# A change to a kernel

A Trainium2 kernel in Tile. Each change is traced through the code before it is run; then its result is given, and at the end why.

## The inputs

From the reference program:

~~~python
D_MODEL = 1024
BATCH = 1
SEQ = 256
DEPTH = 1
GRID_W = 64
CTX_LEN = 256
ATT_HEADS = 8
ATT_KV_HEADS = 2
ATT_GROUP = ATT_HEADS // ATT_KV_HEADS
ATT_HEAD_DIM = 64
ATT_WIDTH = ATT_HEADS * ATT_HEAD_DIM
ATT_KV_WIDTH = ATT_KV_HEADS * ATT_HEAD_DIM
WINDOW = 128
BLOCK = 128
ROPE_BASE = 10000.0
HG_WIDTH = D_MODEL // 2
HG_EXPAND = 128
HG_HEADS = HG_WIDTH // HG_EXPAND
CHUNK = 64
D_FF = 2816
N_MOD = 9
IN_WIDTH = ATT_WIDTH + 2 * ATT_KV_WIDTH + 5 * HG_WIDTH + 2 * D_MODEL
EPS = 1e-6
NEG_INF = -1e30
DEPTH_2 = 2
N_AB_LAYERS = (DEPTH_2 + 1) // 2
N_C_LAYERS = DEPTH_2 // 2
RW_HEADS = 8
RW_HEAD_DIM = 64
RW_DIM = RW_HEADS * RW_HEAD_DIM
DECAY_LORA = 64
ICLR_LORA = 64
GATE_LORA = 128
RW_COLS = 3 * RW_DIM + 2 * DECAY_LORA + 2 * ICLR_LORA + GATE_LORA
RW_SPLITS = (RW_DIM, 2 * RW_DIM, 3 * RW_DIM, 3 * RW_DIM + DECAY_LORA, 3 * RW_DIM + 2 * DECAY_LORA,
             3 * RW_DIM + 2 * DECAY_LORA + ICLR_LORA, 3 * RW_DIM + 2 * DECAY_LORA + 2 * ICLR_LORA)
def setup_inputs(seed=0):
    out = dict(first_inputs(seed))
    for name, value in second_inputs(seed + 1).items():
        if name != "x":
            out[name + "_2"] = value
    return out
def setup_inputs(seed=0):
    import zlib
    import numpy as np
    out = dict(_drawn_inputs(seed))
    spreads = {}
    factors = {'norm_pre': 3.459,
     'norm_post': 3.553,
     'attn_sink': 8.0,
     'hgrn_lb_bwd': 2.862,
     'hgrn_norm': 7.136,
     'norm1_g_2': 2.855,
     'rw_w2_2': 3.354,
     'rw_ln_w_2': 3.634,
     'rw_ln_b_2': 3.663,
     'mla_g_qa_2': 6.811,
     'mla_g_kva_2': 3.649,
     'mla_g_q_2': 8.0,
     'mla_g_k_2': 8.0,
     'gqa_g_q_2': 6.496,
     'gqa_g_k_2': 8.0}
    for name, (base, spread) in spreads.items():
        noise = np.random.default_rng([zlib.crc32(name.encode()), seed]).standard_normal(out[name].shape)
        drawn = base * np.exp(spread * noise) if base else spread * noise
        out[name] = jnp.asarray(drawn.astype(out[name].dtype))
    for name, factor in factors.items():
        out[name] = (out[name] * factor).astype(out[name].dtype)
    return out
~~~

## The kernel

This version passes the check below. Parts that the changes do not touch are left out, as marked.

~~~python
import contextlib
import itertools
import math
import numpy as np
import concourse.bass as bass
import concourse.tile as tile
from concourse import mybir
F32 = mybir.dt.float32
BF16 = mybir.dt.bfloat16
F32R = mybir.dt.float32r
I32 = mybir.dt.int32
U32 = mybir.dt.uint32
# ... lines 13 to 25 left out
def _consts():
    i = np.arange(128)
    s, t = i[:, None], i[None, :]
    same = (s // 64) == (t // 64)
    m = {}
    m["ident"] = (s == t)
    m["ui"] = s <= t
    m["li"] = s >= t
    m["ones"] = np.ones((128, 128))
    m["us"] = s < t
    m["ls"] = s > t
    m["cif"] = (same & (s <= t)) * LDEC
    m["cib"] = (same & (s >= t)) * LDEC
    m["bo"] = same
    m["cen"] = (s == t) - same / 64.0
    p, q = s % 64, t % 64
    m["scf"] = np.where(t < 64, p < q, p <= q)
    m["scb"] = np.where(t < 64, p > q, p >= q)
    m["win0"] = np.where(t > s, -1e30, 0.0)
    m["win1"] = np.where(t < s, -1e30, 0.0)
    m["iota"] = np.broadcast_to(t, (128, 128))
    names = [n for n in m if n not in _MIX]
    mix = np.stack([np.asarray(m[n], np.float32) for n in _MIX])
    tri = np.stack([np.asarray(m[n], np.float32) for n in names])
    a, b = i[:, None] % 64, np.arange(64)[None, :]
    lv = []
    for d in range(2):
        row, col = (a, b) if d == 0 else (b, a)
        m = [(row // (2 * h) == col // (2 * h)) & (row % (2 * h) >= h) & (col % (2 * h) < h) for h in (1, 2, 4, 8, 16, 32)]
        lv += [z | (a == b) if h else z for h, z in enumerate(m)]
    for d in range(2):
        lv += [(b > a if d == 0 else b < a) & ~lv[6 * (1 - d)]] + [~lv[6 * (1 - d) + l] | (a == b) for l in range(1, 6)]
    lv = np.stack([np.asarray(x, np.float32) for x in lv], 1)
    hl = []
    for d in range(2):
        for h in (64, 32, 16, 8, 4, 2, 1):
            x, y = (t, s) if d == 0 else (s, t)
            hl.append((x // (2 * h) == y // (2 * h)) & (x % (2 * h) >= h) & (y % (2 * h) < h))
        hl.append(s == t)
    hl = np.stack([np.asarray(x, np.float32) for x in hl], 1)
    tok = np.arange(T)
    rows = []
    for half in (16, 8):
        fr = (np.float32(10000.0) ** (-np.arange(half, dtype=np.float32) / np.float32(half))).astype(np.float32)
        c_, s_ = [], []
        for pos in (tok // 64, tok % 64):
            ang = pos.astype(np.float32)[:, None] * fr[None, :]
            c, sn = np.cos(ang).astype(np.float32), np.sin(ang).astype(np.float32)
            c_ += [c, c]
            s_ += [-sn, sn]
        rows += [np.concatenate(c_, 1), np.concatenate(s_, 1)]
    cs = np.concatenate(rows, 1).astype(np.float32)
    e = np.arange(16)
    small = np.concatenate([16.0 - e, np.tile([4.0, 3.0, 2.0, 1.0], 1), np.zeros(12)]).astype(np.float32)
    small = np.broadcast_to(small, (128, 32)).copy()
    return names, {"k_tri": tri, "k_mix": mix, "k_lv": np.ascontiguousarray(lv, np.float32),
                   "k_hl": np.ascontiguousarray(hl, np.float32), "k_cs": cs, "k_small": small}
def _rep(ap, n, offset, cols):
    return bass.AP(tensor=ap.tensor, offset=ap.offset + offset, ap=[[0, n], [1, cols]])
class _HT:
    def __init__(self, net, nk, ntok, name, t=None):
        self.per = 1024 // ntok
        self.tiles = [[(t or net.t)(min(self.per, nk - k), ntok, dt=F32R, name=f"{name}_{z}") for k in range(0, nk, self.per)]
                      for z in "hl"]
    def part(self, z, k, c0, n):
        return self.tiles[z][k // self.per][:, k % self.per, c0:c0 + n]
    def pair(self, k, c0, n):
        return self.part(0, k, c0, n), self.part(1, k, c0, n)
    def both(self, k, nk, c0, n):
        a = k % self.per
        return [self.tiles[z][k // self.per][:, a:a + nk, c0:c0 + n] for z in (0, 1)]
class _Cat:
    def __init__(self, *parts):
        self.k = [(h, k) for h, nk in zip(parts[::2], parts[1::2]) for k in range(nk)]
    def pair(self, k, c0, n):
        h, k = self.k[k]
        return h.pair(k, c0, n)
class _Net:
    def __init__(self, tc, io, dbg=None):
        self.tc, self.nc, self.io, self.dbg = tc, tc.nc, io, dbg or {}
        self.slots = None
        self.fill = self.wx = None
        self.wn = {"raw": 0, "hi": 0}
    def pool(self, name, bufs=1, **kw):
        return self.tc.tile_pool(name=name, bufs=bufs, **kw)
# ... lines 111 to 118 stand in the diff
        while True:
            before, self.slots = self.slots, slots
            done = next(steps, self) is self
            self.slots = before
            if done:
                return
            yield
    def t(self, *shape, dt=F32, name="t"):
# ... lines 127 to 134 stand in the diff
    def rows(self, name):
        return [self.t(1024, name=f"{name}{i}") for i in range(2)]
    def acc(self, name="acc"):
        return self.ps.tile([128, 512], F32, name=name, tag="acc", bufs=4)
    def sm(self, name="sm"):
        return self.ps.tile([128, 512], F32, name=name, tag="sm", bufs=4)
    def dram(self, shape, dt, name):
        return self.tc.dram_tile(shape, dt, name=name)
    def dma(self, out, in_):
        return self.nc.sync.dma_start(out=out, in_=in_)
    def mm(self, out, lhsT, rhs, start=True, stop=True):
        self.nc.tensor.matmul(out, lhsT=lhsT, rhs=rhs, start=start, stop=stop)
    def mm3(self, out, l, r, start, stop):
        mm = self.nc.tensor.matmul
        mm(out, lhsT=l[0], rhs=r[0], start=start, stop=False)
        mm(out, lhsT=l[0], rhs=r[1], start=False, stop=False)
        mm(out, lhsT=l[1], rhs=r[0], start=False, stop=stop)
    def tr(self, out, in_):
        self.nc.tensor.transpose(out, in_, self.ident[:in_.shape[0], :in_.shape[0]])
    def act(self, out, in_, f=AF.Copy, **kw):
        self.nc.scalar.activation(out, in_, f, **kw)
    def cp(self, out, in_):
        self.nc.vector.tensor_copy(out=out, in_=in_)
    def tt(self, out, a, b, op, e=None):
        (e or self.nc.vector).tensor_tensor(out=out, in0=a, in1=b, op=op)
    def ts(self, out, a, s1, s2, op0, op1=None, e=None):
        kw = dict(op1=op1) if op1 is not None else {}
        (e or self.nc.vector).tensor_scalar(out=out, in0=a, scalar1=s1, scalar2=s2, op0=op0, **kw)
    def stt(self, out, a, s, b, op0, op1, **kw):
        self.nc.vector.scalar_tensor_tensor(out=out, in0=a, scalar=s, in1=b, op0=op0, op1=op1, **kw)
    def red(self, out, in_, op=OP.add):
        self.nc.vector.tensor_reduce(out=out, in_=in_, axis=AX.X, op=op)
    def split(self, parts, src, e=None):
        self.act(parts[0], src)
        self.tt(parts[1], src, parts[0], OP.subtract, e)
    def rsqrt(self, ss, n, eps):
        m = ss.shape[1]
        t, r = self.t(m, name="rs_t"), self.t(m, name="rs_r")
        self.ts(t, ss, 1.0 / n, eps, OP.mult, OP.add)
        self.tt(r, t, self.mhalf[:, :m], OP.pow, e=self.nc.gpsimd)
        return r
    def row_rms(self, x, n, eps=EPS):
        ss = self.t(1, name="rms_ss")
        self.act(self.junk[:, :n], x, AF.Square, accum_out=ss)
        return self.rsqrt(ss, n, eps)
    def diag(self, r):
        dg = self.t(128, name="diag")
        self.ts(dg, self.ident, r, None, OP.mult)
        return dg
    def w_pool(self, n, extra):
        self.wn[n] += 1
        base = WBUFS[n]
        if self.wx is None or self.wn[n] % (base + extra) < base:
            return self.wp, base
        return self.wx, extra
    def w_raw(self, a, b):
        p, n = self.w_pool("raw", 3)
        return p.tile([128, a, b], F32, name="w_raw", tag="w_raw", bufs=n)
    def w_split(self, raw, e=None):
        p, n = self.w_pool("hi", 1)
        parts = [p.tile([128, *raw.shape[1:]], F32R, name=f"w_{z}", tag=f"w_{z}", bufs=n) for z in ("hi", "lo")]
        self.split(parts, raw, e)
        return parts
    def w(self, ap, a, b, e=None):
        raw = self.w_raw(a, b)
        self.dma(raw, ap.rearrange("(k p) f -> p k f", p=128))
        return self.w_split(raw, e)
    def w_by(self, w, e):
        return lambda k0, kn, c0, n: self.w(w[k0 * 128:(k0 + kn) * 128, c0:c0 + n], kn, n, e)
    def w_cat(self, wg, wu):
        def load(k0, kn, c0, n):
            raw = self.w_raw(kn, 512)
            for i, w in enumerate((wg, wu)):
                self.dma(raw[:, :, i * 256:(i + 1) * 256], w[k0 * 128:(k0 + kn) * 128, :].rearrange("(k p) f -> p k f", p=128))
            return self.w_split(raw)
        return load
    def dump(self, name, ap):
        if name in self.dbg:
            self.dma(self.dbg[name], ap)
    def setup(self, es):
        nc, io = self.nc, self.io
        c = self.cpool = es.enter_context(self.pool("cpool"))
        self.ps = es.enter_context(self.pool("ps", space=PSUM))
        self.wp = es.enter_context(self.pool("wp"))
        self.small = es.enter_context(self.pool("small", reuse_waits="tile"))
# ... lines 220 to 240 left out
        with self.phase("setup"):
# ... lines 242 to 251 left out
            self.vcol = {}
            for n in ("c", "c_ctx", "c_2", "c_ctx_2", "norm_pre", "norm1_g_2", "norm2_g_2"):
                ap = io[n]
                cnt = int(np.prod(ap.tensor.shape)) // 128
                self.dma(vr[r:r + cnt, :], bass.AP(tensor=ap.tensor, offset=ap.offset, ap=[[128, cnt], [1, 128]]))
                self.vcol[n] = r
                r += cnt
            sv = self.t(128, name="sv")
            self.cp(sv, vr)
            self.act(sv[0:32, :], vr[0:32, :], AF.Silu)
            p = self.sm()
            self.tr(p[:, :128], sv)
            self.cp(self.vT, p[:, :128])
    @contextlib.contextmanager
    def modulating(self):
        with self.pool("adp", side="right") as self.adp:
            self.biasr = self.adp.tile([128, 512], F32, name="biasr")
            self.nc.gpsimd.memset(self.biasr, 0.0)
            self.aT = [self.adp.tile([128, 8, 32], F32, name=f"aT{i}") for i in range(2)]
            for i, a in enumerate(self.aT):
                self.nc.vector.memset(a, 0.0)
                self.cp(a[:, :, 0:2], self.vT[:, i * 16:i * 16 + 16].rearrange("p (v k) -> p k v", v=2))
            yield
    def ada(self, pool, which, w, bias, boff, ncols, tag, groups):
        rows = self.dram([2, ncols], F32, f"ada_{tag}")
        for g in range((ncols + 2047) // 2048):
            c0 = g * 2048
            nch = min(4, (ncols - c0) // 512)
            ps = self.sm()
            for k in range(8):
                raws = []
                for c2 in range(nch // 2):
                    raw = self.w_raw(2, 512)
                    self.dma(raw.rearrange("p a b -> p (a b)"), w[k * 128:(k + 1) * 128, c0 + c2 * 1024:c0 + (c2 + 1) * 1024])
                    raws.append(raw)
                for c in range(nch):
                    self.mm(ps[32 * c:32 * c + 32, :], self.aT[which][:, k, :], raws[c // 2][:, c % 2, :], k == 0, k == 7)
                if k < 7:
                    yield
            for c in range(nch):
                self.dma(self.biasr[32 * c:32 * c + 2, :], _rep(bias, 2, boff + c0 + c * 512, 512))
            m = self.adp.tile([128, 512], F32, name="ada_m", bufs=1)
            n = nch * 32
            self.tt(m[:n], ps[:n], self.biasr[:n], OP.add)
            if n < 128:
                self.nc.vector.memset(m[n:], 0.0)
            for c in range(nch):
                self.dma(rows[:, c0 + c * 512:c0 + (c + 1) * 512], m[32 * c:32 * c + 2, :])
            t = pool.tile([128, 4, 4, 2], F32, name=f"mt_{tag}{g}")
            pt = self.sm()
            for blk in range(4):
                self.tr(pt[:, blk * 128:(blk + 1) * 128], m[:, blk * 128:(blk + 1) * 128])
            self.cp(t, pt.rearrange("p (b c r) -> p b c r", b=4, c=4)[:, :, :, 0:2])
            groups.append((rows, t))
            yield
    def tick(self, n=1):
        for _ in range(n):
            if self.fill is not None and next(self.fill, self) is self:
                self.fill = None
    def drain(self):
        while self.fill is not None:
            self.tick()
    def pre(self, groups, jshift, jscale, v, gcol):
        def mod_T(j):
            g, s = divmod(2 * j, 4)
            return groups[g][1][:, :, s:s + 2, v].rearrange("p b c -> p c b")
        gs, sh = self.t(8, name="pre_gs"), self.t(8, name="pre_sh")
        self.cp(sh.rearrange("p (c b) -> p c b", c=2), mod_T(jshift))
        self.stt(gs.rearrange("p (c b) -> p c b", c=2), mod_T(jscale), 1.0,
                 self.vT[:, gcol:gcol + 8].rearrange("p (c b) -> p c b", c=2), OP.add, OP.mult)
        return gs, sh
    def gate(self, groups, j, v, post=None, scale=1.0, out=None):
        if out is None:
            out = self.t(1024, name="gate")
        rows = groups[0][0]
        self.dma(out, _rep(rows, 128, v * rows.shape[1] + j * 1024, 1024))
        if post is not None:
            gp = self.t(1024, name="gate_post")
            self.dma(gp, _rep(post[0], 128, post[1], 1024))
            self.stt(out, out, scale, gp, OP.mult, OP.mult)
# ... lines 332 to 342 stand in the diff
            ps = self.sm()
            for i, (x, dg) in enumerate(tiles):
                self.mm(ps[:, i * 128:(i + 1) * 128], x[:, kk * 128:(kk + 1) * 128], dg)
            h = self.t(n, name="nt_h")
            hi, lo = ht.pair(kk, 0, n)
            for c0, c1, gs, sh in cols:
                if kk % 2:
                    self.act(h[:, c0:c1], ps[:, c0:c1], AF.Identity, scale=gs[:, kk:kk + 1], bias=sh[:, kk:kk + 1])
                else:
                    self.ts(h[:, c0:c1], ps[:, c0:c1], gs[:, kk:kk + 1], sh[:, kk:kk + 1], OP.mult, OP.add)
            if kk % 2:
                self.cp(hi, h)
                self.tt(lo, h, hi, OP.subtract)
            else:
                self.act(hi, h)
                self.tt(lo, h, hi, OP.subtract, self.nc.gpsimd)
        return ht
    def normed_to(self, x, G, y=None, base=None):
        got = {}
        def use(i, c, n, src):
            if c == 0:
                got[i] = y[i] if y else self.t(1024, name="no_y"), self.t(2, name="no_ss")
            yg, ss = got[i]
            self.act(self.junk[:, :n], src, AF.Square, accum_out=ss[:, c // 512:c // 512 + 1])
            self.tt(yg[:, c:c + n], src, G[i][:, c:c + n], OP.mult, self.nc.gpsimd if y else None)
            if c + n == D:
                u, r = self.t(1, name="no_u"), self.t(1, name="no_r")
                self.ts(u, ss[:, 0:1], D * EPS, ss[:, 1:2], OP.add, OP.add)
                self.tt(r, u, self.mhalf[:, :1], OP.pow, self.nc.gpsimd)
                self.stt(x[i], yg, r, (base or x)[i], OP.mult, OP.add)
        return use
    def gated_to(self, x, G):
        def use(i, c, n, ps):
            t = self.t(512, name="gt_t")
            self.tt(t[:, :n], ps[:, :n], G[:, c:c + n], OP.mult)
            self.tt(x[i][:, c:c + n], x[i][:, c:c + n], t[:, :n], OP.add)
        return use
    def transpose_split(self, rows, nk, name):
        ht = self.ht(nk, 256, name)
        for k2 in range(0, nk, 2):
            ps = self.sm()
            for a in range(2):
                for i in range(2):
                    self.tr(ps[:, (a * 2 + i) * 128:(a * 2 + i + 1) * 128], rows(i, k2 + a))
            self.split(ht.both(k2, 2, 0, 256), ps.rearrange("p (a t) -> p a t", a=2))
        return ht
    def proj(self, ht, toks, w, K, chunks, use, kofs=0):
        kt = K // 128
        toks = [t if isinstance(t, tuple) else (ht, t) for t in toks]
        for grp in chunks:
            ps = {}
            step = max(1, min(kt, 1024 // max(n for _, n in grp)))
            def part(k0, kn, c0, n, i, wt):
                src, tcol = toks[i]
                if k0 == 0:
                    ps[i, c0] = self.acc()
                for k in range(kn):
                    self.mm3(ps[i, c0][:, :n], src.pair(kofs + k0 + k, tcol, 128),
                             (wt[0][:, k, :], wt[1][:, k, :]), k0 + k == 0, k0 + k == kt - 1)
            for k0 in range(0, kt, step):
                kn = min(step, kt - k0)
                last = k0 + kn == kt and len(grp) == 2
                wts = []
                for c0, n in grp:
                    wts.append(w(k0, kn, c0, n) if callable(w) else self.w(w[k0 * 128:(k0 + kn) * 128, c0:c0 + n], kn, n))
                    if not last:
                        for i in range(len(toks)):
                            part(k0, kn, c0, n, i, wts[-1])
                for i in range(len(toks) if last else 0):
                    for (c0, n), wt in zip(grp, wts):
                        part(k0, kn, c0, n, i, wt)
                    for c0, n in grp:
                        use(i, c0, n, ps[i, c0])
            if len(grp) != 2:
                for c0, n in grp:
                    for i in range(len(toks)):
                        use(i, c0, n, ps[i, c0])
    def to_rows(self, y):
        def use(i, c, n, ps):
            self.cp(y[i][:, c:c + n], ps[:, :n])
# ... lines 423 to 476 left out
    def ffn256(self, ht, w_in, w_out, y, end):
        for g0 in range(0, 22, 4):
# ... lines 479 to 482 left out
            for f in fs:
                pg = []
                for u in range(2):
                    pg.append(self.acc())
# ... lines 487 to 497 left out
                ats.append(at)
# ... lines 499 to 524 left out
    def attend(self, npair, q_of, k_of, v_of, nk, scale, o_t, ok, sink=None, mask=None):
        nkt = nk // 128
        for pr in range(npair):
            po = self.sm("po")
            pts = [self.t(nkt, 256, name="at_pt") for _ in range(2)]
            for par, pt in enumerate(pts):
                h = 2 * pr + par
                for qt in range(2):
                    s = self.acc("at_s")
                    self.mm(s[:, :nk], q_of(h, qt), k_of(h))
                    if mask is not None:
# ... lines 536 to 539 left out
                    if sink is not None:
# ... lines 541 to 546 left out
                    if sink is not None:
# ... lines 548 to 603 left out
    def mixer1(self, ht, end):
# ... lines 605 to 613 left out
        sq, hg, q, gs = [], [], [], {}
        def use(i, c, n, ps):
# ... lines 616 to 621 left out
            elif c == 768:
                sq.append(self.t(512, name="sq"))
                self.act(sq[i], ps, AF.Silu)
            elif c == 0:
                q.append(self.t(512, name="aq"))
                self.cp(q[i], ps)
            elif c == 2816:
                hg.append(self.t(512, name="hgate"))
                self.act(hg[i], ps, AF.Silu)
            else:
                gs[i, c - 3328] = self.t(512, name="gsig")
                self.act(gs[i, c - 3328], ps, AF.Sigmoid)
        self.proj(ht, (0, 128, 256, 384), w_in, D, [[(1280, 512)], [(1792, 512)], [(2304, 512)], [(512, 256)]], use)
        self.proj(ht, (0, 128), w_in, D, [[(768, 512), (2816, 512)], [(0, 512)], [(3328, 512), (3840, 512)], [(4352, 512), (4864, 512)]], use)
        def gsig(i, c):
            return gs[i, c]
# ... lines 638 to 646 left out
        for d in range(2):
            cols = slice(d * 512, d * 512 + 512)
            for i in range(2):
                ps = self.acc()
                other = i == d
                self.mm(ps, self.k["ls"] if d == 0 else self.k["us"], lf[2 + i][:, cols], True, not other)
                if other:
                    self.mm(ps, self.k["ones"], lf[3 - i][:, cols], False, True)
                e = self.t(512, name="kdec")
                self.act(e, ps, AF.Exp)
                self.tt(fz[2 + i][:, cols], fz[2 + i][:, cols], e, OP.mult)
# ... lines 658 to 689 left out
        for d in range(2):
            self.dma(lvl[d], io["k_hl"][:, 8 * d:8 * d + 8, :])
            ST.append([self.t(4, 128, name="hST") for _ in range(2)])
            SX.append(self.t(4, 128, name="hSX"))
# ... lines 694 to 698 left out
            qe.append(e)
# ... lines 700 to 729 left out
        for i in range(2):
# ... lines 731 to 744 left out
            rd.append(r)
# ... lines 746 to 759 left out
        ps = self.sm()
# ... lines 761 to 788 left out
    def ab_params(self, pool):
# ... lines 790 to 792 left out
        for n in ("rw_mu_2", "rw_a0_2", "rw_k_k_2", "rw_k_a_2", "rw_r_k_2", "rw_ln_w_2", "rw_ln_b_2", "mla_g_qa_2", "mla_g_kva_2",
                  "mla_g_q_2", "mla_g_k_2"):
            ap = self.io[n]
            m = int(np.prod(ap.tensor.shape))
# ... lines 797 to 800 left out
        ps = self.sm()
# ... lines 802 to 830 left out
        ps = self.sm()
# ... lines 832 to 839 left out
        ps = self.sm()
# ... lines 841 to 846 left out
    def mixer_ab(self, ht, keep, is_x, result):
# ... lines 848 to 885 left out
        r0, r1 = [self.rwkv(hf, mixed, LO, sg, a2, g2, keep, is_x, orw[hf]) for hf in range(2)]
        la = self.mla(ht, keep, is_x, om)
# ... lines 888 to 901 left out
    def rwkv(self, hf, mixed, LO, sg, a2, g2, keep, is_x, orw):
# ... lines 903 to 909 left out
        for d in range(2):
            r = slice(64 * d, 64 * d + 64)
            ps = self.sm()
            aT.append(self.t(2, 256, name="ab_a"))
# ... lines 914 to 923 left out
        ps = self.head_spread(rr)
# ... lines 925 to 930 left out
        for d in range(2):
# ... lines 932 to 942 left out
            Dc.append(self.t(2, 4, name="ab_D"))
            self.cp(Dc[d], inc[:, :, :, 63 * (1 - d)])
            ar, bk = self.t(2, 4, 2, 64, name="ab_AR"), self.t(2, 4, 2, 64, name="ab_BK")
            AR.append(ar)
            BK.append(bk)
# ... lines 948 to 1005 left out
        for step in range(4):
            for d in range(2):
# ... lines 1008 to 1032 left out
                Z = keep.get(("Z", d, hf))
                pg = self.sm()
                for h, r, b in heads:
                    o = pg[r, b * 64:(b + 1) * 64]
                    self.mm(o, SC[:, h, 0:64], UV[:, h, :], True, Z is None)
                    if Z is not None:
# ... lines 1039 to 1047 left out
                if not last:
# ... lines 1049 to 1051 left out
                    Zn = self.zp.tile([128, 2, 64], F32, name=f"ab_Z{d}{hf}", bufs=2)
                    db = Dc[d][:, :, c:c + 1].to_broadcast([128, 2, 64])
                    if Z is None:
# ... lines 1055 to 1058 left out
                    keep["Z", d, hf] = Zn
                py = self.sm()
                for h, r, b in heads:
                    o = py[r, b * 64:(b + 1) * 64]
                    if Z is not None:
                        self.mm(o, Z[r, b, :], ar[r, b, c, 1, :], True, False)
                    self.mm(o, UV[:, h, :], SC[:, h, 64:128], Z is None, True)
# ... lines 1066 to 1072 left out
        ps = self.sm()
# ... lines 1074 to 1078 left out
        ps = self.sm()
# ... lines 1080 to 1097 left out
    def mla(self, ht, keep, is_x, om):
# ... lines 1099 to 1105 left out
        def use(pair, ps):
            for a, (c0, n) in enumerate(pair):
                j = (c0 - RW) // 128
                if j == 5:
# ... lines 1110 to 1114 left out
                    kr.append(self.t(2, 32, name="la_kr"))
# ... lines 1116 to 1151 left out
        if is_x:
# ... lines 1153 to 1155 left out
            for n in ("mla_g_q_2", "mla_g_k_2"):
# ... lines 1157 to 1162 left out
                tb.append(t)
# ... lines 1164 to 1184 left out
        keep.setdefault("v", []).extend(vv)
        keep.setdefault("kT", []).append(kTn)
        nk = 256 * len(keep["kT"])
        keys = {}
        def k_of(h):
            if nk == 256:
                return kTn[h // 4][0:96, h % 4, :]
            if h not in keys:
                t = keys[h] = self.t(512, name="mla_kk")
                for z in range(2):
                    nc.gpsimd.tensor_copy(out=t[0:96, z * 256:(z + 1) * 256], in_=keep["kT"][z][h // 4][0:96, h % 4, :])
            return keys[h][0:96, :]
        yield from self.attend(4, lambda h, qt: qT[h // 4][0:96, h % 4, qt * 128:(qt + 1) * 128], k_of,
                    lambda h, kt: keep["v"][kt][:, h, :], nk, 96 ** -0.5, om, 0)
    def gqa(self, ht, hc, x, G):
# ... lines 1200 to 1215 left out
        for g in (gq, gk):
# ... lines 1217 to 1222 left out
            tb.append(t.rearrange("p i u d -> p i (u d)"))
        both = [(ht, 0), (ht, 128), (hc, 0), (hc, 128)]
        def norm(xs, nh):
            ss = self.t(len(xs) * nh, name="gq_ss")
            for j, x in enumerate(xs):
# ... lines 1228 to 1231 left out
            for j, x in enumerate(xs):
                self.tt(x, x, r[:, j * nh:(j + 1) * nh, None].to_broadcast([128, nh, 64]), OP.mult)
        qT, kT = {}, []
        def turn_q(z):
            norm([q[0][z], q[1][z]], 8)
            qr = []
            for i in range(2):
                qr.append(self.t(8, 64, name="gq_qr"))
# ... lines 1240 to 1254 left out
        for i in range(4):
            kr.append(self.t(4, 64, name="gq_kr"))
# ... lines 1257 to 1260 left out
        for z in range(2):
# ... lines 1262 to 1264 left out
            kT.append(self.t(512, name="gq_kT"))
# ... lines 1266 to 1276 left out
    def route(self, ht, n, then):
# ... lines 1278 to 1284 left out
        ps = self.sm()
# ... lines 1286 to 1288 left out
        sc, b, key = [self.t(n, 16, name="ro_s") for _ in range(3)]
        gs, sg, mx = self.t(n, 4, name="ro_gs"), self.t(n, 4, name="ro_sg"), self.t(n, name="ro_mx")
# ... lines 1291 to 1297 left out
        self.red(gs.rearrange("p t g -> p (t g)"), pr, OP.max)
        def first(oh, vals, m, order):
            kv = key[:, :, :m]
# ... lines 1301 to 1305 left out
        first(sg, gs, 4, self.ksm[:, 16:20])
# ... lines 1307 to 1309 left out
        for j in range(2):
            oh, w = self.t(n, 16, name="ro_oh"), self.t(n, name="ro_wt")
            first(oh, b, 16, self.ksm[:, 0:16])
            if j == 0:
                self.stt(b, oh, -1e31, b, OP.mult, OP.add)
            self.tt(key, oh, sc, OP.mult)
            self.red(w, key)
            ohs.append(oh)
            ws.append(w)
# ... lines 1319 to 1324 left out
    def gated(self, ht, toks, wg, wu, wd, use, t=None, late=False, e=None):
# ... lines 1326 to 1333 left out
        for i in range(m):
# ... lines 1335 to 1337 left out
            rows.append(a)
# ... lines 1339 to 1348 left out
    def moe(self, l, xs, groups, gates, cap, full=None):
        nc, io = self.nc, self.io
        n = len(xs)
# ... lines 1352 to 1354 left out
        ht = self.norm_T(groups, "mo_ht")
# ... lines 1356 to 1359 left out
        def take_rows():
            for i in range(n):
# ... lines 1362 to 1376 left out
                rows.append(row)
# ... lines 1378 to 1382 left out
        ps = self.sm()
# ... lines 1384 to 1390 left out
        slot = [self.t(n, dt=I32, name="mo_slot") for _ in range(2)]
# ... lines 1392 to 1395 left out
        def pick_out(z):
            pi = None if pick else self.sm()
            for b in range(nb):
# ... lines 1399 to 1403 left out
                for i in range(n):
                    hot.append(self.t(4, 128, dt=F32R if pick else BF16, name="mo_hot"))
# ... lines 1406 to 1419 left out
        def find_slots():
            if full is not None:
# ... lines 1422 to 1424 left out
                self.red(full, pf[:, :16], OP.max)
# ... lines 1426 to 1429 left out
        G = []
        def use_shared(i, c, w_, p):
            if not G:
                G.extend(gates(tail))
            self.gated_to(xs, G[i])(i, c, w_, p)
        shared = self.gated(ht, [i * 128 for i in range(n)], io["shared_w_gate_2"][l], io["shared_w_up_2"][l],
                            io["shared_w_down_2"][l], use_shared, late=True)
        def own(*shape, dt=F32, name="t"):
            return self.wx.tile([128, *shape], dt, name=name, bufs=4 if pick and name[:4] == "mo_e" else 2)
        t = own if nb == 1 else self.t
        ets = {}
        def tail(name, bufs):
            if self.tails is None:
                return self.t(1024, name="mo_" + name)
            return self.tails.tile([128, 1024], F32, name="mo_" + name, bufs=bufs)
        def expert(e):
# ... lines 1446 to 1460 left out
                hg = t(1024, name="mo_hg")
                nc.gpsimd.indirect_dma_start(out=hg, out_offset=None, in_=hd,
                                             in_offset=bass.IndirectOffsetOnAxis(ap=idx[e * nb + b], axis=0))
                kn = min(4, et.per)
                for k0 in range(0, 8, kn):
                    ps = self.sm()
                    for k in range(kn):
                        self.tr(ps[:, k * 128:(k + 1) * 128], hg[:, (k0 + k) * 128:(k0 + k + 1) * 128])
                    self.split(et.both(k0, kn, b * 128, 128), ps[:, :kn * 128].rearrange("p (k t) -> p k t", k=kn))
            yield
            yr = [t(1024, name="mo_yr") for _ in range(nb)]
            def use(i, c, n_, p):
                (self.act if c else self.cp)(yr[i][:, c:c + n_], p[:, :n_])
            cols = [e % 2 * 128] if pick else [b * 128 for b in range(nb)]
            yield from self.gated(et, cols, io["moe_w_gate_2"][l, e], io["moe_w_up_2"][l, e],
                                  io["moe_w_down_2"][l, e], use, t, e=nc.gpsimd if e < NE - 2 else None)
            for b in range(nb):
                nc.scalar.dma_start(out=yd[e * cap + b * 128:e * cap + (b + 1) * 128, :], in_=yr[b])
        if nb > 1:
            for z in range(1, 4):
                pick_out(z)
            find_slots()
            for _ in range(2):
                next(shared)
            for e in range(NE):
                for _ in expert(e):
                    pass
        else:
            live = [shared]
            for e in range(NE + 2):
                if e < NE:
                    live.append(expert(e))
                if e < NE and e % 4 == 1 and e < 13:
                    pick_out(e // 4 + 1)
                if e == 2:
                    live.remove(shared)
                    find_slots()
                for g in live[::-1]:
                    if next(g, self) is self:
                        live.remove(g)
        for _ in shared:
            pass
        for i in range(n):
            t = tail("t", 2)
            for j in range(2):
                yg = own(1024, name="mo_hg") if self.tails and i < 2 and j == 0 else tail("yg", 2)
                nc.gpsimd.indirect_dma_start(out=yg, out_offset=None, in_=yd,
                                             in_offset=bass.IndirectOffsetOnAxis(ap=slot[j][:, i:i + 1], axis=0))
                if j == 0:
                    self.act(t, yg, scale=ws[j][:, i:i + 1])
                else:
                    self.stt(t, yg, ws[j][:, i:i + 1], t, OP.mult, OP.add)
            self.tt(t, t, G[i], OP.mult)
            self.tt(xs[i], xs[i], t, OP.add)
    def run(self, out):
        nc, io = self.nc, self.io
        with contextlib.ExitStack() as es:
            self.setup(es)
            rp = es.enter_context(self.pool("rp"))
            save = self.dram([4, 128, D], F32, "save")
            def load(n, p, name):
                ts_ = [p.tile([128, 1024], F32, name=f"{name}{i}") for i in range(2)]
                for i in range(2):
                    self.dma(ts_[i], io[n][0, i * 128:(i + 1) * 128, :])
                return ts_
            x = load("x", rp, "x")
            mods2 = es.enter_context(self.pool("mods2"))
            m2 = [[], []]
            def ada2(l, mods):
                return self.ada(mods, 1, io["ada_w_2"][l], io["ada_b_2"], l * 6 * D, 6 * D, f"b{l}", m2[l])
            with self.pool("mods1", side="right") as mods1, self.pool("rc", side="right") as rc:
                m1 = []
                ada1 = self.ada(mods1, 0, io["w_ada"][0], io["b_ada"], 0, 9 * D, "a", m1)
                n0 = self.vcol["norm_pre"]
                def pre1(j, v):
                    return self.pre(m1, 3 * j, 3 * j + 1, v, n0 + 8 * j)
                def gate1(j, v, sc):
                    return self.gate(m1, 3 * j + 2, v, (io["norm_post"], j * D), sc * math.sqrt(D))
                xc = load("ctx", rc, "xc")
                with self.modulating(), self.phase("p1", f=23, b=8):
# ... lines 1541 to 1547 stand in the diff
                        return self.normed_to(x + xc, [G[0], G[0], G[1], G[1]], y)
                    self.ffn512(ht, io["ffn1_w_in"][0], io["ffn1_w_out"][0], y, end)
                    self.drain()
                for i in range(2):
# ... lines 1552 to 1558 stand in the diff
                    for i in range(2):
                        self.dump(f"x2{i}", x[i])
                n1, n2 = self.vcol["norm1_g_2"], self.vcol["norm2_g_2"]
                def pre2(l, j, v):
                    return self.pre(m2[l], 3 * j, 3 * j + 1, v, (n1, n2)[j] + 8 * l)
                def gate2(l, j, v, out=None):
                    return self.gate(m2[l], 3 * j + 2, v, out=out)
                keep = {}
                zp = contextlib.ExitStack()
                self.zp = zp.enter_context(self.pool("zp"))
                with self.phase("abp", b=0, f=0, q=0):
                    self.ab_params(self.zp)
                for i in range(2):
                    self.dma(save[i], x[i])
                with self.phase("p3", s=8, h=2, q=2, f=4, b=6) as p3:
                    def end():
                        G = [gate1(2, 0, 0.5)] * 2
                        base = [self.t(1024, name="x_was") for _ in range(2)]
                        for i in range(2):
# ... lines 1578 to 1589 stand in the diff
                    self.drain()
                    for i in range(2):
# ... lines 1592 to 1598 stand in the diff
                    self.dma(save[i], x[i])
            zp.close()
            xc = [rp.tile([128, 1024], F32, name=f"c{i}") for i in range(2)]
            for i in range(2):
                self.dma(xc[i], save[2 + i])
            full = rp.tile([128, 2], F32, name="full")
            self.rest(pre2, gate2, x, xc, out, (128, 128), full)
            with self.phase("flag"):
                m, mi = self.t(1, name="fl_m"), self.t(1, dt=I32, name="fl_i")
                self.red(m, full, OP.max)
                self.cp(mi, m)
                fullest = nc.values_load(mi[0:1, 0:1], min_val=0, max_val=4 * 128)
                with self.tc.If(fullest > 128):
                    for i, t in enumerate(x + xc):
                        self.dma(t, save[i])
                    self.rest(pre2, gate2, x, xc, out, (512, 256))
    def rest(self, pre2, gate2, x, xc, out, caps, full=None):
        u = "" if full is not None else "z"
        first = full is not None
        with (self.pool("tails", reuse_waits="tile", side="right") if first else contextlib.nullcontext()) as self.tails, \
                self.phase("mo0" + u, **(dict(f=10, b=7, q=3) if first else dict(f=24, b=6, q=3))), \
                (self.pool("wx0", reuse_waits="tile") if first else contextlib.nullcontext()) as self.wx:
            def gates(l, vs, tail):
                for v in vs:
# ... lines 1623 to 1629 stand in the diff
                self.dump(f"m0c{i}", xc[i])
# ... lines 1631 to 1643 stand in the diff
_INS = ["x", "c", "ctx", "c_ctx", "w_ada", "b_ada", "norm_pre", "norm_post", "ffn1_w_in", "ffn1_w_out",
        "ffn2_w_in", "ffn2_w_out", "mix_w_in", "attn_sink", "hgrn_lb_fwd", "hgrn_lb_bwd", "hgrn_norm",
        "w_o_attn", "w_o_hgrn", "w_out", "c_2", "ctx_2", "c_ctx_2", "ada_w_2", "ada_b_2", "norm1_g_2",
        "norm2_g_2", "ab_w_in_2", "ab_w_out_2", "rw_mu_2", "rw_w0_2", "rw_w2_2", "rw_a0_2", "rw_a2_2",
        "rw_k_k_2", "rw_k_a_2", "rw_r_k_2", "rw_g2_2", "rw_ln_w_2", "rw_ln_b_2", "mla_g_qa_2",
        "mla_w_q_up_2", "mla_g_kva_2", "mla_w_kv_up_2", "mla_g_q_2", "mla_g_k_2", "gqa_w_in_2",
        "gqa_w_out_2", "gqa_g_q_2", "gqa_g_k_2", "router_w_2", "router_b_2", "moe_w_gate_2", "moe_w_up_2",
        "moe_w_down_2", "shared_w_gate_2", "shared_w_up_2", "shared_w_down_2"]
def kernel(**inputs):
    import concourse.bacc as bacc
    from concourse.bass_utils import run_bass_kernel_spmd
    nc = bacc.Bacc("TRN2", target_bir_lowering=False, num_devices=1)
    arrays, io = {}, {}
    data = {n: np.ascontiguousarray(inputs[n]) for n in _INS}
    data.update(_consts()[1])
    for name, a in data.items():
        arrays[f"in_{name}"] = a
        io[name] = nc.dram_tensor(f"in_{name}", a.shape, mybir.dt.from_np(a.dtype), kind="ExternalInput").ap()
    out = nc.dram_tensor("out_0", (1, T, D), F32, kind="ExternalOutput").ap()
    with tile.TileContext(nc, schedule_with_timeline_sim=True) as tc:
        _Net(tc, io).run(out)
    r = run_bass_kernel_spmd(nc, [arrays], core_ids=[0])
    return r.results[0]["out_0"]
~~~

## The check

Each version is built for the chip and then run in the instruction-level simulator with its race detector on. The run must end, and the outputs must be finite and agree with the reference within bounds. A version can fail by a data race, a semaphore race, a deadlock, NaN or inf, wrong values, a read of memory that it has not written, or a refusal by the build. The simulator fills memory that was never written with NaN and refuses most reads of bytes that still belong to an earlier tile. Tile gives a tile its slot at its first write; tiles of one tag take their slots in the order in which the code first writes them, while other ready work may be reordered; a deadlock over slots is found when the kernel is built.

## Change 1, to the kernel above

~~~diff
--- before.py
+++ after.py
@@ -111,8 +111,9 @@
     @contextlib.contextmanager
     def phase(self, name, **counts):
         with self.pool(name, reuse_waits="tile") as p:
-            own = {k: (p, n) for k, n in dict(dict(q=4, b=8, f=8), **counts).items()}
-            before, self.slots = self.slots, dict(dict(s=(self.small, 32), h=(self.small, 6)), **own)
+            own = {k: (p, n, "sl_" + k) for k, n in dict(dict(q=4, b=8, f=8), **counts).items()}
+            small = dict(s=(self.small, 24, "sl_s"), h=(self.small, 4, "sl_h"), n_s=(self.small, 12, "sl_ns"), n_h=(self.small, 3, "sl_nh"))
+            before, self.slots = self.slots, dict(small, **own)
             yield self.slots
             self.slots = before
     def within(self, slots, steps):
@@ -127,8 +128,8 @@
         n = int(np.prod(shape))
         for size, key in ((32, "s"), (128, "h"), (256, "q"), (520, "b"), (1024, "f")):
             if n <= size:
-                p, bufs = self.slots[key]
-                return p.tile([128, *shape], dt, name=name, tag="sl_" + key, bufs=bufs)
+                p, bufs, tag = self.slots[key]
+                return p.tile([128, *shape], dt, name=name, tag=tag, bufs=bufs)
         raise ValueError(shape)
     def ht(self, nk, ntok, name, t=None):
         return _HT(self, nk, ntok, name, t)
@@ -332,11 +333,15 @@
         return out
     def norm_T(self, groups, name="h"):
         tiles, cols = [], []
-        for xs, gs, sh in groups:
+        before = self.slots
+        if "s" not in before or before["s"][0] is self.small:
+            self.slots = dict(before, s=before["n_s"], h=before["n_h"])
+        for xs, mod in groups:
             c0 = len(tiles) * 128
             for x in xs:
                 tiles.append((x, self.diag(self.row_rms(x, D))))
-            cols.append((c0, len(tiles) * 128, gs, sh))
+            cols.append((c0, len(tiles) * 128, *mod()))
+        self.slots = before
         n = len(tiles) * 128
         ht = self.ht(8, n, name)
         for kk in range(8):
@@ -1541,7 +1546,7 @@
                     while not m1:
                         next(ada1)
                     self.fill = itertools.chain(ada1, ada2(0, mods2))
-                    ht = self.norm_T([(x,) + pre1(0, 0), (xc,) + pre1(0, 1)])
+                    ht = self.norm_T([(x, lambda: pre1(0, 0)), (xc, lambda: pre1(0, 1))])
                     y = self.rows("y") + self.rows("yc")
                     def end():
                         G = [gate1(0, v, 0.5) for v in range(2)]
@@ -1552,7 +1557,7 @@
                     self.dump(f"x1{i}", x[i])
                     self.dump(f"c1{i}", xc[i])
                 with self.phase("p2", f=16, b=22):
-                    ht = self.norm_T([(x,) + pre1(1, 0), (xc,) + pre1(1, 1)])
+                    ht = self.norm_T([(x, lambda: pre1(1, 0)), (xc, lambda: pre1(1, 1))])
                     for i in range(2):
                         self.dma(xc[i], io["ctx_2"][0, i * 128:(i + 1) * 128, :])
                     self.mixer1(ht, lambda: self.normed_to(x, [gate1(1, 0, 1.0)] * 2))
@@ -1578,12 +1583,12 @@
                             self.dma(base[i], save[i])
                         return self.normed_to(x, G, x, base)
                     def feed():
-                        ht = self.norm_T([(x,) + pre1(2, 0)])
+                        ht = self.norm_T([(x, lambda: pre1(2, 0))])
                         yield
                         yield from self.ffn256(ht, io["ffn2_w_in"][0], io["ffn2_w_out"][0], x, end)
                     self.fill = self.within(p3, feed())
                     with self.phase("ab1", f=8, b=20, q=8):
-                        self.mixer_ab(self.norm_T([(xc,) + pre2(0, 0, 1)]), keep, False, lambda: (xc, gate2(0, 0, 1)))
+                        self.mixer_ab(self.norm_T([(xc, lambda: pre2(0, 0, 1))]), keep, False, lambda: (xc, gate2(0, 0, 1)))
                         for i in range(2):
                             self.dump(f"l00{i}", xc[i])
                             self.dma(save[2 + i], xc[i])
@@ -1592,7 +1597,7 @@
                         self.dump(f"x3{i}", x[i])
             with self.modulating(), self.phase("ab0", f=13, b=23, q=9):
                 self.fill = ada2(1, mods2)
-                self.mixer_ab(self.norm_T([(x,) + pre2(0, 0, 0)]), keep, True, lambda: (x, gate2(0, 0, 0)))
+                self.mixer_ab(self.norm_T([(x, lambda: pre2(0, 0, 0))]), keep, True, lambda: (x, gate2(0, 0, 0)))
                 self.drain()
                 for i in range(2):
                     self.dump(f"l01{i}", x[i])
@@ -1623,7 +1628,7 @@
                     g = gate2(l, 1, v, tail("G", len(vs)))
                     yield g
                     yield g
-            self.moe(0, x + xc, [(x,) + pre2(0, 1, 0), (xc,) + pre2(0, 1, 1)], lambda tail: gates(0, (0, 1), tail), caps[0],
+            self.moe(0, x + xc, [(x, lambda: pre2(0, 1, 0)), (xc, lambda: pre2(0, 1, 1))], lambda tail: gates(0, (0, 1), tail), caps[0],
                      full[:, 0:1] if full is not None else None)
             for i in range(2):
                 self.dump(f"m0x{i}", x[i])
@@ -1631,13 +1636,13 @@
         self.wx = self.tails = None
         with self.phase("gq" + u, f=17, b=14, q=16):
             with self.tc.high_priority(offset=100):
-                ht = self.norm_T([(x,) + pre2(1, 0, 0)])
-            self.gqa(ht, self.norm_T([(xc,) + pre2(1, 0, 1)]), x, gate2(1, 0, 0))
+                ht = self.norm_T([(x, lambda: pre2(1, 0, 0))])
+            self.gqa(ht, self.norm_T([(xc, lambda: pre2(1, 0, 1))]), x, gate2(1, 0, 0))
             for i in range(2):
                 self.dump(f"l1{i}", x[i])
         with self.phase("mo1" + u, **(dict(f=9, b=10) if first else dict(f=18, b=6))), \
                 (self.pool("wx1", reuse_waits="tile") if first else contextlib.nullcontext()) as self.wx:
-            self.moe(1, x, [(x,) + pre2(1, 1, 0)], lambda tail: gates(1, (0,), tail), caps[1], full[:, 1:2] if full is not None else None)
+            self.moe(1, x, [(x, lambda: pre2(1, 1, 0))], lambda tail: gates(1, (0,), tail), caps[1], full[:, 1:2] if full is not None else None)
         self.wx = None
         for i in range(2):
             self.dma(out[0, i * 128:(i + 1) * 128, :], x[i])
~~~

### Trace

1. The diff, hunk by hunk.
   - `phase`: slot entries become triples `(pool, bufs, tag)`. In `self.small`, tag `sl_s` goes from 32 to 24 buffers and `sl_h` from 6 to 4. New tags are `sl_ns` with 12 and `sl_nh` with 3.
   - `t`: unpacks three values and uses the stored tag.
   - `norm_T`: swaps in `n_s`/`n_h` for the `row_rms`, `diag` and `mod()` tiles, then restores `self.slots`. Groups become `(xs, mod)` pairs.
   - p1, p2, p3 `feed`, ab1, ab0, mo0, gq, mo1: each call passes a lambda in place of an evaluated `pre` result.

2. The triple format. Question: does any reader still unpack two values? The printed readers are `t`, which unpacks three, and `norm_T`, which reads `before["s"][0]`. `within` passes whole dictionaries. Keys `q`, `b` and `f` keep tags `sl_q`, `sl_b`, `sl_f`, the same strings that `"sl_" + key` gave. Phase p3 gives its own `s=8, h=2`; `dict(small, **own)` lets these override, with tags `sl_s`/`sl_h` in pool p3. That format is consistent in the printed lines.

3. The lambdas. Each is called inside the same `norm_T` call, so late binding cannot catch a later value. `*mod()` expands to `gs, sh`, so a `cols` entry is still `(c0, c1, gs, sh)`, as `for c0, c1, gs, sh in cols` expects. `pre` returns tiles it has itself written with `cp` and `stt`. For p1, `while not m1: next(ada1)` still runs first. `pre1(0, ·)` reads columns of modulation rows 0 and 1, both in group 0 (`divmod(0, 4)` and `divmod(2, 4)`). These reads have a writer.

4. `sl_ns` in a call with four tiles, in allocation order. Group 0, tile 0: `rms_ss`, `rs_t`, `rs_r` (1 to 3); tile 1: 4 to 6; then `pre_gs`, `pre_sh` (7, 8). Group 1: 9 to 11 and 12 to 14; then 15, 16. With 12 buffers, number 13 needs a slot already released, such as that of number 1, the first `rms_ss`, whose last reader is `self.ts(t, ss, ...)`, already past. Number 15 can take a released slot such as that of number 3, `rs_r`, read last by the first `diag`. Numbers 7 and 8 live to the end of the `kk` loop, and no tile of this call reaches their slots. The sixteen requests fit for `sl_ns` on its own.

5. `sl_nh` in the same call. `diag` does `dg = self.t(128, name="diag")`; 128 elements give key `"h"`. Question: which entry is that in p1? `phase("p1", f=23, b=8)` names no `s`, so `before["s"][0] is self.small` holds and `h` becomes `(self.small, 3, "sl_nh")`. The p1 call has `x` (two tiles, from `load`) and `xc` (two tiles), so four diagonals are requested under a tag of three buffers.

6. Lifetimes of those four, run by hand. The loop `for x in xs: tiles.append((x, self.diag(...)))` writes dg0, dg1 into slots 0, 1, then dg2 into slot 2. dg3 needs a slot of `sl_nh`; the only way is for dg0, dg1 or dg2 to be released. Their readers are `self.mm(ps[:, i * 128:(i + 1) * 128], x[:, kk * 128:(kk + 1) * 128], dg)` for every `kk` from 0 to 7. A tile is released only after all of its accessors, so dg0 goes free only after the matmul of `kk = 7`, `i = 0`.

7. Can `kk = 7`, `i = 0` run without dg3? At `kk = 0` the matmuls of i = 0, 1, 2 can run, and i = 3 reads dg3, unwritten. TensorE issue order alone already puts `kk = 7` behind it if the code order is kept: the Trainium skill states that matmuls start and complete in program order.

8. Suppose instead that the scheduler moves ready matmuls forward across `kk`. `ps = self.sm()` draws from tag `sm` with 4 buffers of one bank each. `kk = 0, 1, 2, 3` take at most all four. `kk = 4` needs the ps of one of `kk = 0, 1, 2, 3` released, and the readers of each include the `ts` or `act` for the second column group, columns 256 to 512. That read covers columns 384 to 512, written by the i = 3 matmul with dg3. So `kk = 4` waits on dg3, dg3 waits on `kk = 7`, and `kk = 7` comes after `kk = 4` in the first-write order of the `sm` tag. The cycle closes under reordering too.

9. Does some other line break it? The old version had `h=(self.small, 6)`, so four diagonals fitted with two spare. The new tag has no second pool, and the `self.slots = before` line comes after all diagonals have been allocated. `reuse_waits="tile"` concerns waits on reuse; dg0 still has unissued readers, so reuse cannot be legal. Nothing printed closes the cycle.

10. Remaining calls. p2 passes `(x, ...), (xc, ...)`, also four diagonals, and the mo0 call in `moe` does the same through `norm_T(groups, "mo_ht")`; both hit the same cycle. ab1, ab0 and mo1 make two diagonals, which fit in 3. gq makes two calls of two; the second call's second diagonal waits only for the first call's matmuls, which do not depend on it. In p3 `feed`, `s` belongs to p3, so `h` has 2 buffers for two diagonals.

11. Space and other tags. `sl_s` plus `sl_ns` is 36 against 32, and `sl_h` plus `sl_nh` is 7 against 6: at most 4 × 128 + 1 × 512 = 1024 bytes more per partition. The total cannot be formed from the printed lines. Whether 24 and 4 suffice for users such as `mixer1` and `moe` rests partly on lines left out.

12. Weighing. The shortage of `sl_nh` appears in the very first `norm_T`, on every schedule, and does not depend on data. A refusal for 1 KiB of extra space is possible but less supported. The forecast is a deadlock over slots: dg3 can never receive its slot, and the build should find this.

Verdict before the run: it deadlocks (chance of passing: 3 in 100).

### Result

The version deadlocked.

~~~text
DeadlockException: Deadlock detected!
Tile sm_322 (needed by I-323, InstMatmult from kernel.py::147) is waiting for a slot of tag 'sm' (without tag= or offset=, a tile's tag is its name) of pool 'ps' (bufs=4); all of that tag's slots are held by sm_282, sm_292, sm_302, sm_312.
Tile diag_268 (needed by I-269, InstTensorScalarPtr from kernel.py::163) is waiting for a slot of tag 'sl_nh' of pool 'small' (bufs=3); all of that tag's slots are held by diag_240, diag_248, diag_260.
Tile w_raw_451 (needed by I-452, InstDMACopy from kernel.py::145) is waiting for a slot of tag 'w_raw' (without tag= or offset=, a tile's tag is its name) of pool 'wp' (bufs=4); all of that tag's slots are held by w_raw_379, w_raw_381, w_raw_417, w_raw_419.
If the tiles on a line above must be live at the same time, raise bufs= for their tag or give some of them another tag.
  line 1668, in kernel: with tile.TileContext(nc, schedule_with_timeline_sim=True) as tc:
~~~

## Trying a fix

Steps 5 to 8 found it: diag_268 is the fourth diagonal, and diag_240, diag_248 and diag_260 hold all three `sl_nh` slots; sm_322 is the `kk = 4` bank of step 8. The repair must supply four `n_h` buffers, the most that one printed `norm_T` call needs.

~~~diff
--- before.py
+++ after.py
@@ -113,5 +113,5 @@
         with self.pool(name, reuse_waits="tile") as p:
             own = {k: (p, n, "sl_" + k) for k, n in dict(dict(q=4, b=8, f=8), **counts).items()}
-            small = dict(s=(self.small, 24, "sl_s"), h=(self.small, 4, "sl_h"), n_s=(self.small, 12, "sl_ns"), n_h=(self.small, 3, "sl_nh"))
+            small = dict(s=(self.small, 24, "sl_s"), h=(self.small, 4, "sl_h"), n_s=(self.small, 12, "sl_ns"), n_h=(self.small, 4, "sl_nh"))
             before, self.slots = self.slots, dict(small, **own)
             yield self.slots
~~~

With four `sl_nh` slots, dg3 is written without waiting for `kk = 7`, so the `sm` banks drain. The cost is 512 bytes per partition; the space total is not printed. The larger risk is a hidden shortage in `sl_h`: `route` with n = 4 asks for three `ro_s` and two `ro_oh` tiles, at least five requests on four slots, and fits only if the left-out lines of `first` finish with `b` early. A pass is somewhat likelier than not. Chance of passing: 57 in 100.

The patched version was refused by the build.

~~~text
ValueError: Not enough space for pool "ab1" with 80.625 kb per partition, max_allocated=0 in MemoryType.SB. There was 80.46875 kb per partition left
  Pool allocated at kernel.py:113
  line 1669, in kernel: _Net(tc, io).run(out)
  line 1522, in run: with contextlib.ExitStack() as es:
~~~

### A second try, on top of the first

The first try's slot deadlock was not reached: the build stops earlier, while `run` lays out pools, on space its patch used up. Pool "ab1" wants 80.625 kb and 80.46875 kb is left, so 0.15625 kb, 160 bytes, is missing. `small` stays open under ab1, and the fourth `n_h` buffer put 128 × 4 = 512 bytes into it; with three the layout had passed. The fourth diagonal is needed, so the bytes must come from another tag. `n_s` can give them: `gs` and `sh` of two groups hold four slots, and while the second group's `rms_ss`, `rs_t`, `rs_r` are made only two are held, each of these tiles being freed before the next but one. Eight buffers of 32 bytes less give 256; one `sl_s` buffer gives likely 128 more.

~~~diff
--- before.py
+++ after.py
@@ -113,5 +113,5 @@
         with self.pool(name, reuse_waits="tile") as p:
             own = {k: (p, n, "sl_" + k) for k, n in dict(dict(q=4, b=8, f=8), **counts).items()}
-            small = dict(s=(self.small, 24, "sl_s"), h=(self.small, 4, "sl_h"), n_s=(self.small, 12, "sl_ns"), n_h=(self.small, 4, "sl_nh"))
+            small = dict(s=(self.small, 23, "sl_s"), h=(self.small, 4, "sl_h"), n_s=(self.small, 4, "sl_ns"), n_h=(self.small, 4, "sl_nh"))
             before, self.slots = self.slots, dict(small, **own)
             yield self.slots
~~~

The tags come to 23 × 128 + 4 × 32 + 8 × 512 = 7168 bytes, exactly the 32 × 128 + 6 × 512 of the passing kernel, so every phase should fit. Four `sl_ns` slots serve a four-tile call in order. The remaining risk is a deadlock in `sl_h` at four buffers, in `route` or the left-out mixers, or in `sl_s` at 23. That risk is substantial, but the counts look near what is needed. Chance of passing: 62 in 100.

The patched version passed the check.

The run confirms that four `sl_nh`, four `sl_ns`, 23 `sl_s` and four `sl_h` buffers build, fit and give right values in the simulator; the patched version was not run on a chip. The patch cures the fault. It gives up eight `sl_ns` buffers and one `sl_s` buffer. The `sl_h` risk in `route` was a guess at left-out lines: four suffice, but not shown why. That 23 `sl_s` buffers are enough also rests on left-out lines; only the run shows it. The second try speaks of "the first try's slot deadlock", but that deadlock is change 1's; no run showed one in the first try.

## Why change 1 failed

The deciding rule, from the code and the build's message, is that tiles live together need as many buffers under their tag. The earlier kernel was protected by `h=(self.small, 6)`, which held all the diagonals of one `norm_T` call with two to spare.

The second fault came from the first repair. Its rule is that the buffers of every tag without `offset=` add to the pool's size per partition, and a pool that stays open, here `small`, takes those bytes from each phase opened under it. A tag can give up only buffers beyond the most tiles that must be live together; `sl_ns` had such a surplus.

On a chip. The build stops while the instructions are being ordered, so no program exists and nothing reaches a chip.

The trace in hindsight. Steps 5 and 6 decided it: the count of diagonals and their lifetimes. Step 8 also holds, and its matmuls did move ahead across `kk`.

The last sentence of step 9 says the opposite of what it means: the printed lines do close the cycle, as steps 6 to 8 show, and nothing printed breaks it.

Step 11's 1024 bytes is an upper bound that counts an `sl_ns` buffer like an `sl_s` one; step 12 is wrong to take it as 1 KiB of extra space. `pre_gs` and `pre_sh`, the largest `sl_ns` tiles, hold 8 floats, 32 bytes. With 128 bytes for an `sl_s` buffer, the change comes to 24 × 128 + 12 × 32 + 7 × 512 = 7040 bytes, below the 7168 of the kernel before it. Space was no danger to the change itself, whose pools had been laid out when the deadlock was found, but became one for its first repair.

The failing run alone did not settle what step 10 says of p2 and mo0, nor the left-out users in step 11. The patched version shows that four diagonals fit wherever they are asked for, and that 23 buffers of `sl_s` and 4 of `sl_h` suffice.

To carry over. When a change moves tiles to a new tag, count how many of them one call keeps live until its last reader, for the largest call, and compare that with the tag's buffers; then see whether another tag's slots, here `sm`, close the cycle when later work is moved forward. Before adding a buffer, sum the bytes of the pools that are open together, and where they do not fit, take the space from a tag that has more buffers than tiles that must be live together.
